# A change to a kernel

A Trainium2 kernel in raw Bass. Each change is traced through the code before it is run; then its result is given, and at the end why.

## The inputs

From the reference program:

~~~python
D_MODEL = 1024
BATCH = 1
SEQ = 256
DEPTH = 2
MLA_HEADS = 8
MLA_NOPE = 64
MLA_ROPE = 32
MLA_V = 64
Q_LORA = 384
KV_LORA = 256
ROPE_BASE = 10000.0
DSA_HEADS = 8
DSA_DIM = 64
IDX_HEADS = 8
IDX_DIM = 32
TOPK_MAX = 256
D_MIX = MLA_HEADS * MLA_V + DSA_HEADS * DSA_DIM
N_EXPERTS = 16
N_GROUPS = 4
EXPERTS_PER_GROUP = N_EXPERTS // N_GROUPS
TOP_K_EXPERTS = 2
GROUP_SCORE_K = 2
D_FF_EXPERT = 512
ALPHA = (2.0 * DEPTH) ** 0.25
BETA = (8.0 * DEPTH) ** -0.25
Q_BLOCK = 128
LN_EPS = 1e-5
RMS_EPS = 1e-6
SPLIT_SIZES = (Q_LORA, KV_LORA, MLA_ROPE, DSA_HEADS * DSA_DIM, DSA_DIM, DSA_DIM,
               IDX_HEADS * IDX_DIM, IDX_DIM, IDX_HEADS)
SPLIT_POINTS = tuple(int(v) for v in np.cumsum(SPLIT_SIZES)[:-1])
IN_COLS = int(sum(SPLIT_SIZES))
DSA_V_START = int(sum(SPLIT_SIZES[:5]))
N_A_LAYERS = DEPTH // 2
N_B_LAYERS = DEPTH - N_A_LAYERS
HG_HEADS = 8
HG_DIM = D_MODEL // HG_HEADS
HG_CHUNK = 32
SW_Q_HEADS = 16
SW_KV_HEADS = 4
SW_WINDOW = 128
REL_BUCKETS = 32
def setup_inputs(seed=0):
    out = dict(first_inputs(seed))
    for name, value in second_inputs(seed + 1).items():
        if name != "x":
            out[name + "_2"] = value
    return out
def setup_inputs(seed=0):
    import zlib
    import numpy as np
    out = dict(_drawn_inputs(seed))
    spreads = {}
    factors = {'q_norm_g': 8.0,
     'kv_norm_g': 8.0,
     'router_bias': 3.987,
     'hgrn_lb_logits_2': 4.801,
     'hgrn_gnorm_w_2': 30.892,
     'swa_sinks_2': 24.175,
     'rel_bias_2': 4.093,
     'ffn_conv_b_2': 8.0}
    for name, (base, spread) in spreads.items():
        noise = np.random.default_rng([zlib.crc32(name.encode()), seed]).standard_normal(out[name].shape)
        drawn = base * np.exp(spread * noise) if base else spread * noise
        out[name] = __import__('jax').numpy.asarray(drawn.astype(out[name].dtype))
    for name, factor in factors.items():
        out[name] = (out[name] * factor).astype(out[name].dtype)
    return out
~~~

## The kernel

This version passes the check below. Parts that the changes do not touch are left out, as marked.

~~~python
from contextlib import ExitStack
import numpy as np
import concourse.bass as bass
from concourse import mybir
from concourse.alu_op_type import AluOpType as ALU
F32 = mybir.dt.float32
F32R = mybir.dt.float32r
I32 = mybir.dt.int32
U32 = mybir.dt.uint32
ACT = mybir.ActivationFunctionType
AX = mybir.AxisListType
P = 128
T = 256
NT = T // P
D = 1024
KD = D // P
DEPTH = 2
# ... lines 18 to 21 left out
Q_LORA, KV_LORA, ROPE, HEADS, HD, IDX_HEADS, IDX_DIM = 384, 256, 32, 8, 64, 8, 32
# ... lines 23 to 39 left out
NK = sum(KEYS)
SLOPES = [2.0 ** (-8.0 * (h + 1) / HEADS) for h in range(HEADS)]
E, GROUPS, EPG, FF = 16, 4, 4, 512
CAP = 64
PAIRS = E // 2
MF = FF // P
HG_HEADS, HG_DIM = 8, 128
LEVELS = [1, 2, 4, 8, 16, 32, 64]
SWQ, SWKV, SWD = 16, 4, 64
# ... lines 49 to 53 left out
NSLOT = 12
EXTRA = 6
SLOT = 2048
RAW_SLOTS = 6
DOWN = GC // 2
# ... lines 59 to 64 left out
        self.place, self.before, self.step, self.turns = place, before, 0, 1
# ... lines 66 to 87 left out
def const_arrays():
    t = np.arange(T, dtype=np.float32)
    half = ROPE // 2
# ... lines 91 to 94 left out
    before = np.triu(np.ones((P, P), np.float32), 1)
# ... lines 96 to 131 left out
def plan():
    ring, banks = Ring(NSLOT + EXTRA), Ring(8)
    ring.size = RAW_SLOTS
# ... lines 135 to 139 left out
    def job(*name, bank=None):
        J[name] = banks.take(bank)
    plan_norm(job, 0, "in", False)
    job(0, "gains")
    for l in range(DEPTH):
# ... lines 145 to 150 left out
                  "q00", "q01", "q10", "q11", "krT", "kn0", "kn1", "kn2", "kn3", "v0", "v1", "qT0", "qT1", "qT2", "qT3"]:
            job(l, n)
        plan_heads(job, l, 2 * HEADS)
# ... lines 154 to 161 stand in the diff
                    load((l, f"{m}{e}{i}p{p}"), ("quarter_used", 2 * (PAIRS * l + p) + q + 1, 0) if q < 2 else (l, ("Hg", "Hu")[q - 2] + str(p)), places.pop(0))
            for i in range(2):
                for e in range(2):
                    load((l, f"w{e}{i}p{p}"), (l, f"Y1{p}") if i else ("rows_used", PAIRS * l + p + 1, 0), places.pop(0))
        order.append(("overflow", l, [n for n in order[-12:]]))
        for n in range(4):
            job(l, f"G0{n}", bank=n % 2)
        for p in range(PAIRS + 1):
            if p < PAIRS:
                job(l, f"Hg{p}", bank=2)
                job(l, f"Hu{p}", bank=3)
            if p:
                for n, b in (("M00", 7), ("M01", 5), ("M10", 6), ("M11", 3)):
                    job(l, f"{n}{p - 1}", bank=b)
            if p < PAIRS:
                job(l, f"A{p}", bank=4)
                for n in range(4 if p % 2 and p < PAIRS - 1 else 0):
                    job(l, f"G{p // 2 + 1}{n}", bank=n % 2)
                job(l, f"ST{p}", bank=7)
                job(l, f"Y0{p}", bank=5)
                job(l, f"Y1{p}", bank=6)
# ... lines 183 to 263 left out
def build(nc, io, out):
    W, J, freed, order = plan()
    with ExitStack() as ctx:
        def sb(name, shape, dt=F32):
            return ctx.enter_context(nc.sbuf_tensor(name, shape, dt))
        sems = {}
        def sem(name):
            if name not in sems:
                sems[name] = ctx.enter_context(nc.semaphore(name))
            return sems[name]
        bank_full = [sem(f"bank_full{b}") for b in range(8)]
        bank_free = [sem(f"bank_free{b}") for b in range(8)]
        slot_full = [sem(f"slot_full{s}") for s in range(NSLOT + EXTRA)]
        bank = [ctx.enter_context(nc.psum_tensor(f"bank{b}", [P, 512], F32)) for b in range(8)]
        slots = [sb(f"slot{s}", [P, SLOT]) for s in range(RAW_SLOTS)]
        with ExitStack() as first_block:
            slots += [first_block.enter_context(nc.sbuf_tensor(f"slot{s}", [P, SLOT], F32)) for s in range(RAW_SLOTS, NSLOT)]
# ... lines 281 to 284 left out
        x_tok = sb("x_tok", [P, NT, D])
        res = sb("res", [P, NT, D])
        with ExitStack() as routed:
            onehot, tok_high = (routed.enter_context(nc.sbuf_tensor(*n, F32R)) for n in (("onehot", [P, NT, E * CAP]), ("tok_high", [P, NT, D])))
# ... lines 289 to 291 left out
        ln_gb = sb("ln_gb", [P, 2, D])
# ... lines 293 to 295 left out
        tables = sb("tables", [P, (len(LEVELS) + 1) * P])
        causal, negdist, before = tables[:, 0:NK], tables[:, NK:2 * NK], tables[:, 2 * NK:2 * NK + P]
# ... lines 298 to 303 stand in the diff
        ln_mv = sb("ln_mv", [P, NT, 2])
        ln_std = sb("ln_std", [P, NT])
# ... lines 306 to 311 left out
        pos = sb("pos", [P, CAP])
# ... lines 313 to 326 left out
        rounds = sb("rounds", [P, DEPTH], I32)
        slot_gates = sb("slot_gates", [P, PAIRS])
# ... lines 329 to 334 left out
        hidden = [("xe", KD, 4 * CAP), ("silu", FF), ("act", FF), ("actT", MF, 2 * CAP)]
        with ExitStack() as expert_stage:
            def stage(name, shape, dt=F32R):
                return expert_stage.enter_context(nc.sbuf_tensor(name, shape, dt))
            stage("under_hidden", [P, sum(int(np.prod(n[1:])) for n in hidden)], F32)
            tok_low = stage("tok_low", [P, NT, D])
# ... lines 341 to 366 left out
        def spread(tokens, t):
            return tokens[:, t, :].rearrange("p (h q c) -> p h c q", h=2, c=4)
        def grouped(tokens, t):
            return tokens[:, t, :].rearrange("p (h c q) -> p h c q", h=2, c=4)
# ... lines 371 to 377 left out
        G = carve([("qT", 8, T), ("kraw", 2, T), ("kR", SWKV, T), ("v", NT, T), ("prob", 6, NK)])
# ... lines 379 to 388 left out
        def loaded(eng, name, i=None):
            u = W[name]
            v = 16 * (u.before + 1)
            eng.wait_ge(slot_full[u.place], v if i is None else v + i * (16 * u.step))
            return u
        def reuse(pe, name, i=None):
            u = J[name]
            if u.before > 0:
                pe.wait_ge(bank_free[u.place], at(u, i))
            return bank[u.place]
        def done(ins, name):
            ins.then_inc(bank_full[J[name].place], 1)
# ... lines 401 to 405 left out
        def evacuated(eng, name, i=None):
            eng.wait_ge(bank_free[J[name].place], at(J[name], i, 1))
        class Chain:
            def __init__(self, eng, name):
                self.eng, self.sem, self.n, self.base = eng, sem(name), 0, None
            def __call__(self, ins):
                self.n += 1
                ins.then_inc(self.sem, 1)
                self.eng.wait_ge(self.sem, self.n if self.base is None else self.base + self.n)
# ... lines 415 to 417 left out
        def more_rounds(eng, l):
            eng.wait_ge(sem("rounds_ready"), l + 1)
            return eng.value_load(rounds[0:1, l:l + 1], min_val=0, max_val=T // CAP - 1)
# ... lines 421 to 487 left out
        def _(sp):
            last, begun = {}, set()
            sp.dma_start(ident[:, :], io["c_ident"]).then_inc(sem("ident_in"), 16)
            for t in range(NT):
                sp.dma_start(x_tok[:, t, :], io["x"][0, P * t:P * (t + 1), :]).then_inc(sem(f"x_in{t}"), 16)
# ... lines 493 to 512 left out
            def overflow(l, body):
                n_rounds = more_rounds(sp, l)
                with sp.If(n_rounds > 0):
                    with sp.Fori(0, n_rounds) as r:
                        with sp.Fori(0, PAIRS) as p:
                            sp.wait_ge(over(l, "added"), r * PAIRS + p + 1)
                            for name in body:
                                for src, k, n in w_src(name, p):
                                    sp.dma_start(slot(W[name], k, n), rows_of(name, src, k)).then_inc(over(l, "loaded"), 16)
                    sp.wait_ge(over(l, "done"), 1)
# ... lines 523 to 535 left out
            for t in range(NT):
                sp.wait_ge(sem("ln_done"), norms - NT + t + 1)
                sp.dma_start(out[0, P * t:P * (t + 1), :], x_tok[:, t, :]).then_inc(sem("stored"), 16)
            sp.wait_ge(sem("stored"), 16 * NT)
        @block.gpsimd
        def _(pool):
            pool.memset(ones[:, :], 1.0).then_inc(sem("pool_set"), 1)
            pool.memset(eps[:, 0:1], LN_EPS).then_inc(sem("pool_set"), 1)
            pool.memset(eps[:, 1:2], RMS_EPS).then_inc(sem("pool_set"), 1)
# ... lines 545 to 549 left out
            def norm_rows(k, g, b):
                if k:
                    pool.wait_ge(sem("ln_done"), 2 * k)
                pool.dma_start(ln_gb[:, 0, :], g.unsqueeze(0).to_broadcast([P, D])).then_inc(sem("ln_rows"), 16)
                pool.dma_start(ln_gb[:, 1, :], b.unsqueeze(0).to_broadcast([P, D])).then_inc(sem("ln_rows"), 16)
# ... lines 555 to 588 left out
            pool.wait_ge(sem("ln_done"), 8)
# ... lines 590 to 622 left out
        def _(act):
# ... lines 624 to 632 left out
            def copy(dst, src):
                return nc.scalar.activation(dst, src, ACT.Copy)
# ... lines 635 to 640 left out
            def split_slot(l, name, n):
                raw = slot(loaded(act, (l, name)), KD, 256)
# ... lines 643 to 651 left out
            def std_of(k, t):
                act.wait_ge(sem("ln_moments"), 2 * k + t + 1)
                nc.scalar.activation(ln_std[:, t:t + 1], ln_mv[:, t, 1:2], ACT.Sqrt, bias=eps[:, 0:1]).then_inc(sem("ln_root"), 1)
            def norm_std(k):
                for t in range(NT):
                    std_of(k, t)
            def norm_and_transposed(l):
# ... lines 659 to 672 stand in the diff
                if j >= 4:
                    act.wait_ge(sem("out_used"), 4 * l + j - 3)
# ... lines 675 to 692 left out
            def mixer(l):
# ... lines 694 to 727 left out
                nc.scalar.activation(A["rstd"][:, 0, :], b[:, 0:T], ACT.Sqrt, bias=eps[:, 1:2], scale=1.0 / Q_LORA)
                drained(nc.scalar.activation(A["rstd"][:, 1, :], b[:, T:2 * T], ACT.Sqrt, bias=eps[:, 1:2], scale=1.0 / KV_LORA), (l, "ms"))
                for i, n in enumerate("de"):
# ... lines 731 to 749 left out
                for j in range(4, 8):
                    split_out(l, j)
            def experts(l):
                b = produced(act, (l, "logit"))
                drained(nc.scalar.activation(aff[:, :, :], b[:, 0:NT * E].rearrange("p (t e) -> p t e", t=NT), ACT.Sigmoid), (l, "logit"))
                def tokens(j, n):
                    b = produced(act, (l, f"G{j}{n}"))
                    drained(copy(B["xe"][:, 2 * n:2 * n + 2, :], b[:, :].rearrange("p (c n) -> p c n", c=2)), (l, f"G{j}{n}"))
                def pair(p):
                    b = produced(act, (l, f"Hg{p}"))
                    drained(nc.scalar.activation(B["silu"], b[:, :], ACT.Silu), (l, f"Hg{p}"))
                    b = produced(act, (l, f"A{p}"))
                    drained(copy(B["actT"], b[:, :].rearrange("p (c n) -> p c n", c=MF)), (l, f"A{p}"))
                    if p % 2 and p < PAIRS - 1:
                        for n in range(4):
                            tokens(p // 2 + 1, n)
                    b = produced(act, (l, f"ST{p}"))
                    for e in range(2):
                        rows = slice(CAP * e, CAP * (e + 1))
                        copy(slot_gates[rows, p:p + 1], b[rows, T + 2 * p + e:T + 2 * p + e + 1])
                    drained(copy(onehotT[:, p % 2, :], b[:, 0:T]), (l, f"ST{p}"))
                    evacuated(act, (l, f"ST{p}"))
                    for g in range(2):
                        b = produced(act, (l, f"Y{g}{p}"))
                        nc.scalar.activation(y_high[:, 512 * g:512 * (g + 1)], b[:, :], ACT.Copy, scale=slot_gates[:, p:p + 1]).then_inc(sem("y_high"), 1)
                for n in range(4):
                    tokens(0, n)
                for p in range(PAIRS):
                    pair(p)
            def overflow(l):
                n_rounds = more_rounds(act, l)
                with act.If(n_rounds > 0):
                    with act.Fori(0, n_rounds) as r:
                        with act.Fori(0, PAIRS) as p:
                            n = r * PAIRS + p
                            act.wait_ge(over(l, "pe"), 5 * n + 1)
                            for g in range(2):
                                copy(B["xe"][:, 4 * g:4 * g + 4, 0:P], bank[g][:, :].rearrange("p (c n) -> p c n", c=4))
                            copy(B["sgp"], bank[6][:, 0:T]).then_inc(over(l, "act"), 1)
                            act.wait_ge(over(l, "pe"), 5 * n + 2)
                            nc.scalar.activation(B["silu"], bank[2][:, :], ACT.Silu).then_inc(over(l, "act"), 1)
                            act.wait_ge(over(l, "pe"), 5 * n + 3)
                            copy(B["actT"], bank[4][:, :].rearrange("p (c n) -> p c n", c=MF)).then_inc(over(l, "act"), 1)
                            act.wait_ge(over(l, "pe"), 5 * n + 4)
                            for g in range(2):
                                last = copy(B["y"][:, 512 * g:512 * (g + 1)], bank[5 + g][:, :])
                            last.then_inc(over(l, "act"), 1)
# ... lines 797 to 808 left out
            def recurrent():
                names = [f"h{n}{i}" for n in "qf" for i in range(4)]
                def split_rows(n):
                    u = loaded(act, (2, rows_name(n)))
                    for ab in range(2):
                        half = slice(SLOT // 2 * ab, SLOT // 2 * (ab + 1))
                        copy(flat(w_high[n % 2])[:, half], slots[u.place][:, half]).then_inc(sem("high_ready"), 1)
# ... lines 816 to 826 left out
                for i in range(4):
# ... lines 828 to 832 left out
                    drained(nc.scalar.activation(C["Pd"][:, 2 * i:2 * i + 2, :], b[:, :].rearrange("p (c n) -> p c n", c=2), ACT.Sigmoid), (2, f"hf{i}"))
# ... lines 834 to 852 left out
                for t in range(NT):
                    act.wait_ge(sem("head_sums"), t + 1)
                    sums = hsum[:, HG_HEADS * t:HG_HEADS * (t + 1)]
                    nc.scalar.activation(sums, sums, ACT.Sqrt, bias=eps[:, 1:2], scale=1.0 / HG_DIM).then_inc(sem("head_roots"), 1)
# ... lines 857 to 863 left out
            def split_down(l, i):
# ... lines 865 to 867 left out
                for k in range(2):
                    half = slice(SLOT // 2 * k, SLOT // 2 * (k + 1))
                    copy(flat(w_high[i % 2])[:, half], slots[u.place][:, half]).then_inc(sem("high_ready"), 1)
# ... lines 871 to 917 left out
            drained(copy(G["v"], b[:, :].rearrange("p (c n) -> p c n", c=2)), (3, "vv"))
            b = produced(act, (3, "kv0"))
            split_slot(3, names[2], KV_UNIT + 2)
            drained(copy(G["kraw"], b[:, :].rearrange("p (c n) -> p c n", c=2)), (3, "kv0"))
            for i in range(4):
# ... lines 923 to 925 left out
                drained(copy(G["qT"][:, 2 * i:2 * i + 2, :], b[:, :].rearrange("p (c n) -> p c n", c=2)), (3, f"sq{i}"))
                if i == 0:
                    for j in range(SWKV):
                        b = produced(act, (3, f"kR{j}"))
                        drained(copy(G["kR"][:, j, :], b[:, 0:T]), (3, f"kR{j}"))
# ... lines 931 to 938 left out
        def _(dve):
# ... lines 940 to 956 left out
                    dve.wait_ge(sem("ln_rows"), 32 * (k + 1))
# ... lines 958 to 986 left out
            def low_out(l, j):
                dve.wait_ge(sem("high_ready"), 2 * OUT_UNIT[l] + j + 1)
                V.tensor_tensor(ring_half(w_low, j), out_half(l, j), ring_half(w_high, j).bitcast(F32), ALU.subtract).then_inc(sem("split"), 1)
            def low_mix(l, j):
                b = produced(dve, (l, f"O{j}"))
                dve.wait_ge(sem("mix_high"), HEADS * l + j + 1)
                drained(V.tensor_tensor(x_low[:, j, :], b[:, 0:T], x_high[:, j, :].bitcast(F32), ALU.subtract), (l, f"O{j}"))
            def mixer(l):
# ... lines 995 to 1020 left out
                half = ROPE // 2
# ... lines 1022 to 1028 left out
                V.tensor_tensor(dst[:, :, NOPE + half:QK], dst[:, :, NOPE + half:QK], tmp[:, :, half:ROPE], ALU.add).then_inc(sem("kr_roped"), 1)
# ... lines 1030 to 1035 left out
                for t in range(NT):
                    q = A["q_tok"][:, t, :].rearrange("p (h n) -> p h n", h=HEADS)
                    x1, x2 = q[:, :, NOPE:NOPE + half], q[:, :, NOPE + half:QK]
                    rt = A["rt"][:, :, :].rearrange("p a b -> p (a b)").rearrange("p (j h n) -> p j h n", j=4, h=HEADS)
                    c = rope_cs[:, t:t + 1, 0:half].to_broadcast([P, HEADS, half])
                    s = rope_cs[:, t:t + 1, half:ROPE].to_broadcast([P, HEADS, half])
# ... lines 1042 to 1045 left out
                    V.tensor_tensor(x1, rt[:, 0], rt[:, 1], ALU.subtract)
# ... lines 1047 to 1058 left out
                for p in range(HEADS + 4):
# ... lines 1060 to 1066 left out
                    if 1 <= p <= HEADS:
                        reciprocals(l, p - 1)
                    if 2 <= p < HEADS + 2:
# ... lines 1070 to 1076 stand in the diff
                evacuated(dve, (l, "logit"))
                link(V.tensor_tensor(biased[:, :, :], aff[:, :, :], rbias[:, :].unsqueeze(1).to_broadcast([P, NT, E]), ALU.add))
                v = biased[:, :, :].rearrange("p t (g k) -> p (t g) k", g=GROUPS)
# ... lines 1080 to 1092 left out
                for t in range(NT):
                    last = V.tensor_scalar(chosen[:, t, :], gidx[:, :], bestf[:, t, 0:1], 1.0, ALU.is_equal, ALU.subtract)
# ... lines 1095 to 1103 left out
                dve.wait_ge(sem("chosen_ready"), l + 1)
                link(V.tensor_tensor(gates[:, :, :], aff[:, :, :], chosen[:, :, :], ALU.mult))
                link(V.tensor_reduce(wsum[:, :], gates[:, :, :], AX.X, ALU.add))
# ... lines 1107 to 1112 stand in the diff
                for first, n in ((0, 4), (4, E - 4)):
                    for t in range(NT):
                        last = V.tensor_tensor(onehot[:, t, CAP * first:CAP * (first + n)].rearrange("p (e s) -> p e s", e=n),
                                               rank[:, t, first:first + n].unsqueeze(2).to_broadcast([P, n, CAP]),
                                               pos[:, :].unsqueeze(1).to_broadcast([P, n, CAP]), ALU.is_equal)
                    last.then_inc(sem("slots_ready"), 1)
                evacuated(dve, (l, "rank"))
                link(V.tensor_scalar(most[:, 1:2], most[:, 0:1], float(CAP), None, ALU.is_gt))
                for r in range(2, T // CAP):
# ... lines 1122 to 1131 stand in the diff
                        for h in range(2):
                            b = produced(dve, (l, f"M{t}{h}{p}"))
                            r = res[:, t, 512 * h:512 * (h + 1)]
                            drained(V.tensor_tensor(r, r, b[:, :], ALU.add), (l, f"M{t}{h}{p}"))
                for p in range(PAIRS):
                    b = produced(dve, (l, f"Hu{p}"))
                    evacuated(dve, (l, f"Hg{p}"))
                    columns = "p (h q k) -> p h k q"
                    drained(V.tensor_tensor(B["act"].rearrange("p (h k q) -> p h k q", h=2, k=2), B["silu"].rearrange(columns, h=2, k=2),
                                            b[:, :].rearrange(columns, h=2, k=2), ALU.mult), (l, f"Hu{p}"))
                    if p:
                        add(p - 1)
                    for g in range(2):
                        c = slice(512 * g, 512 * (g + 1))
# ... lines 1146 to 1157 stand in the diff
                        V.tensor_scalar(rank[:, :, :], rank[:, :, :], float(CAP), None, ALU.subtract).then_inc(over(l, "ranked"), 1)
                        with dve.Fori(0, PAIRS) as p:
                            n = r * PAIRS + p
                            dve.wait_ge(over(l, "ranked"), r + 1)
                            two = bass.ds(2 * p, 2)
                            for t in range(NT):
                                last = V.tensor_tensor(B["S"][:, t, 0:P].rearrange("p (e s) -> p e s", e=2),
                                                       rank[:, t, two].unsqueeze(2).to_broadcast([P, 2, CAP]),
                                                       pos[:, :].unsqueeze(1).to_broadcast([P, 2, CAP]), ALU.is_equal)
                            last.then_inc(over(l, "slots"), 1)
                            dve.wait_ge(over(l, "slots"), 2 * n + 1)
                            for t in range(NT):
                                last = V.tensor_tensor(B["SG"][:, t, 0:P].rearrange("p (e s) -> p e s", e=2),
                                                       B["S"][:, t, 0:P].rearrange("p (e s) -> p e s", e=2),
                                                       gates[:, t, two].unsqueeze(2).to_broadcast([P, 2, CAP]), ALU.mult)
                            last.then_inc(over(l, "slots"), 1)
                            dve.wait_ge(over(l, "act"), 4 * n + 2)
                            columns = "p (h q k) -> p h k q"
                            V.tensor_tensor(B["act"].rearrange("p (h k q) -> p h k q", h=2, k=2), B["silu"].rearrange(columns, h=2, k=2),
                                            bank[3][:, :].rearrange(columns, h=2, k=2), ALU.mult).then_inc(over(l, "hidden"), 1)
                            dve.wait_ge(over(l, "pe"), 5 * n + 5)
                            for t in range(NT):
                                for h in range(2):
                                    y = res[:, t, 512 * h:512 * (h + 1)]
                                    last = V.tensor_tensor(y, y, bank[out_banks[2 * t + h]][:, :], ALU.add)
                            last.then_inc(over(l, "added"), 1)
                            dve.wait_ge(over(l, "added"), n + 2)
                    V.tensor_copy(most[:, 3:4], most[:, 0:1]).then_inc(over(l, "done"), 1)
# ... lines 1186 to 1195 stand in the diff
                    dve.wait_ge(sem("x_high_ready"), 4 * times_before + n + 1)
                    x = (slice(None), slice(4 * g, 4 * g + 4), slice(P * t, P * (t + 1)))
                    b = produced(dve, (l, f"{y}xT{t}{g}"))
                    drained(V.tensor_tensor(x_low[x], b[:, :].rearrange("p (c n) -> p c n", c=4), x_high[x].bitcast(F32), ALU.subtract), (l, f"{y}xT{t}{g}"))
            def low_slot(l, name, n):
                raw = slot(W[(l, name)], KD, 256)
                for ab in range(2):
                    dve.wait_ge(sem("high_ready"), 2 * n + ab + 1)
                    V.tensor_tensor(w_low[n % 2][:, ab, :, :], raw[:, :, P * ab:P * (ab + 1)], w_high[n % 2][:, ab, :, :].bitcast(F32), ALU.subtract)\
                        .then_inc(sem("split"), 1)
            def recurrent():
# ... lines 1207 to 1214 left out
                V.tensor_tensor(lb[:, 0:2, :], lb[:, 0:2, :], lb[:, 2:3, :].to_broadcast([P, 2, 8]), ALU.subtract).then_inc(sem("lb_shifted"), 1)
# ... lines 1216 to 1222 left out
                def low_rows(n):
                    u = W[(2, rows_name(n))]
                    for ab in range(2):
                        half = slice(SLOT // 2 * ab, SLOT // 2 * (ab + 1))
                        dve.wait_ge(sem("high_ready"), 2 * (HG_UNIT + 8 + n) + ab + 1)
                        V.tensor_tensor(flat(w_low[n % 2])[:, half], slots[u.place][:, half], flat(w_high[n % 2])[:, half].bitcast(F32), ALU.subtract)\
# ... lines 1229 to 1286 left out
            def low_down(l, i):
                raw = slots[W[(l, f"Fw{i}")].place]
                for k in range(2):
                    half = slice(SLOT // 2 * k, SLOT // 2 * (k + 1))
                    dve.wait_ge(sem("high_ready"), 2 * (FFN_UNIT[l] + 2 * STEPS + i) + k + 1)
                    V.tensor_tensor(flat(w_low[i % 2])[:, half], raw[:, half], flat(w_high[i % 2])[:, half].bitcast(F32), ALU.subtract).then_inc(sem("split"), 1)
                dve.wait_ge(sem("g_high"), (l - 2) * DOWN + i + 1)
                V.tensor_tensor(g_low[i % 2][:, :, :], F["gT"][:, 2 * i:2 * i + 2, :], g_high[i % 2][:, :, :].bitcast(F32), ALU.subtract).then_inc(sem("g_low"), 1)
# ... lines 1295 to 1372 left out
        def _(pe):
            mm = nc.tensor.matmul
# ... lines 1375 to 1378 left out
            def tok(t):
                return slice(P * t, P * (t + 1))
# ... lines 1381 to 1388 left out
            def heads(l, n, score, value, probs, probsT):
                for p in range(n // 2 + 3):
                    if p < n // 2:
                        bs = [reuse(pe, (l, f"S{2 * p + i}")) for i in range(2)]
# ... lines 1393 to 1423 left out
            def split_out(l):
                bs = [[reuse(pe, (l, f"y{t}{h}")) for h in range(2)] for t in range(NT)]
# ... lines 1426 to 1552 left out
            def route(l):
# ... lines 1554 to 1557 left out
                for t in range(NT):
                    for g in range(2):
                        pe.wait_ge(sem(("ln_half", "ln_done")[g]), 4 * l + t + 1)
                        b = reuse(pe, (l, f"yxT{t}{g}"))
                        for c in range(4):
                            last = nc.tensor.transpose(b[:, tok(c)], x_tok[:, t, tok(4 * g + c)], ident[:, :])
                        done(last, (l, f"yxT{t}{g}"))
                    for c in range(KD):
                        if c % 4 == 0:
                            evacuated(pe, (l, f"yxT{t}{c // 4}"))
                        last = mm(scores[:, E * t:E * (t + 1)], xT[:, c, tok(t)], router[:, c, :], start=(c == 0), stop=(c == KD - 1))
# ... lines 1569 to 1571 left out
                mm(b[:, 0:E], before, chosen[:, 0, :], start=True, stop=True)
                mm(b[:, E:2 * E], before, chosen[:, 1, :], start=True, stop=False)
                mm(b[:, E:2 * E], ones[:, :], chosen[:, 0, :], start=False, stop=True)
                done(product(b[:, 2 * E:3 * E], lambda c: ones[:, :], lambda c: chosen[:, c, :], NT), (l, "rank"))
            def gate_up(l, banks_gu, xe, names):
                for q, (m, half) in enumerate((m, half) for half in range(2) for m in "gu"):
                    ws = [slot(W[(l, f"{m}{e}{half}{names}")], 4, 512) for e in range(2)]
                    for c in range(4):
                        for e in range(2):
                            rows = slice(CAP * e, CAP * (e + 1))
                            last = mm(banks_gu["gu".index(m)][rows, :], xe[:, 4 * half + c, rows], ws[e][:, c, :],
# ... lines 1583 to 1590 stand in the diff
                                  start=(c == 0), stop=(c == MF - 1))
                    yield h, last
            def experts(l):
                def tokens(j, n):
                    b = reuse(pe, (l, f"G{j}{n}"))
                    for i in range(2):
                        parts = [(x, t) for t in range(NT) for x in (tok_high, tok_low)]
                        for k, (x, t) in enumerate(parts):
                            last = mm(b[:, T * i:T * (i + 1)], x[:, t, tok(2 * n + i)], onehot[:, t, 4 * CAP * j:4 * CAP * (j + 1)],
                                      start=(k == 0), stop=(k == len(parts) - 1))
                    done(last, (l, f"G{j}{n}"))
                def scatter(p):
                    evacuated(pe, (l, f"ST{p}"))
                    for t in range(NT):
                        for h in range(2):
                            b = reuse(pe, (l, f"M{t}{h}{p}"))
                            evacuated(pe, (l, f"Y{h}{p}"))
                            c = slice(512 * h, 512 * (h + 1))
                            mm(b[:, :], onehotT[:, p % 2, tok(t)], y_high[:, c], start=True, stop=False)
                            done(mm(b[:, :], onehotT[:, p % 2, tok(t)], y_low[:, c], start=False, stop=True), (l, f"M{t}{h}{p}"))
# ... lines 1611 to 1617 stand in the diff
                        loaded(pe, (l, f"g{e}0{names}"))
                    for q, last in gate_up(l, bs, B["xe"][:, :, P * (p % 2):P * (p % 2 + 1)], names):
                        if q < 2:
# ... lines 1621 to 1626 stand in the diff
                                loaded(pe, (l, f"{m}{e}{half}{names}"))
                    if p:
                        scatter(p - 1)
                    b = reuse(pe, (l, f"A{p}"))
                    evacuated(pe, (l, f"Hu{p}"))
                    for c in range(MF):
                        last = nc.tensor.transpose(b[:, tok(c)], B["act"][:, tok(c)], ident[:, :])
                    done(last, (l, f"A{p}"))
                    if p == 0:
                        pe.wait_ge(sem("slots_ready"), 2 * l + 2)
                        pe.wait_ge(sem("gates_ready"), l + 1)
                    if p % 2 and p < PAIRS - 1:
                        for n in range(4):
                            tokens(p // 2 + 1, n)
                    b = reuse(pe, (l, f"ST{p}"))
                    hot = [onehot[:, t, tok(p)].bitcast(F32) for t in range(NT)]
                    for t in range(NT):
                        nc.tensor.transpose(b[:, tok(t)], hot[t], ident[:, :])
                    for t in range(NT):
                        last = mm(b[:, T:T + E], hot[t], gates[:, t, :], start=(t == 0), stop=(t == NT - 1))
# ... lines 1647 to 1661 stand in the diff
                    tokens(0, n)
                for p in range(PAIRS):
                    pair(p)
                scatter(PAIRS - 1)
            def overflow(l):
                n_rounds = more_rounds(pe, l)
                with pe.If(n_rounds > 0):
                    with pe.Fori(0, n_rounds) as r:
                        with pe.Fori(0, PAIRS) as p:
                            n = r * PAIRS + p
                            pe.wait_ge(over(l, "added"), n + 1)
                            pe.wait_ge(over(l, "slots"), 2 * n + 2)
                            for g in range(2):
                                for c in range(4):
                                    product(bank[g][:, tok(c)], lambda t: spread(x_tok, t)[:, g, c, :], lambda t: B["S"][:, t, 0:P], NT)
                            for t in range(NT):
                                last = nc.tensor.transpose(bank[6][:, tok(t)], B["SG"][:, t, 0:P], ident[:, :])
                            last.then_inc(over(l, "pe"), 1)
                            pe.wait_ge(over(l, "act"), 4 * n + 1)
                            pe.wait_ge(over(l, "loaded"), 16 * 12 * (n + 1))
                            for q, last in gate_up(l, [bank[2], bank[3]], B["xe"][:, :, 0:P], f"p{PAIRS - 1}"):
                                if q == 3:
                                    last.then_inc(over(l, "pe"), 1)
                            pe.wait_ge(over(l, "hidden"), n + 1)
                            for c in range(MF):
                                last = nc.tensor.transpose(bank[4][:, tok(c)], B["act"][:, tok(c)], ident[:, :])
                            last.then_inc(over(l, "pe"), 1)
                            pe.wait_ge(over(l, "act"), 4 * n + 3)
                            for c in range(MF):
                                for h, last in down(l, [bank[5], bank[6]], c, f"p{PAIRS - 1}"):
                                    pass
                            last.then_inc(over(l, "pe"), 1)
                            pe.wait_ge(over(l, "act"), 4 * n + 4)
                            for t in range(NT):
                                for h in range(2):
                                    last = mm(bank[out_banks[2 * t + h]][:, :], B["sgp"][:, tok(t)], B["y"][:, 512 * h:512 * (h + 1)], start=True, stop=True)
                            last.then_inc(over(l, "pe"), 1)
            for l in range(DEPTH):
# ... lines 1700 to 1703 left out
                transpose_x(l, "m", lambda t, g: pe.wait_ge(sem(("ln_half", "ln_done")[g]), 4 * l + 2 + t + 1))
# ... lines 1705 to 1789 left out
            def next_x(l, y, k):
                transpose_x(l, y, lambda t, g: pe.wait_ge(sem(("ln_half", "ln_done")[g]), 2 * k + t + 1))
# ... lines 1792 to 1794 left out
            def feed_forward(l):
# ... lines 1796 to 1812 left out
                bs = [[reuse(pe, (l, f"z{t}{h}")) for h in range(2)] for t in range(NT)]
                def unit(i, tiles, halves=range(2)):
# ... lines 1815 to 1817 left out
                    for k in range(2):
                        first, final = i == 0 and k == 0, i == DOWN - 1 and k == 1
# ... lines 1820 to 1843 left out
            transpose_x(2, "z", lambda t, g: pe.wait_ge(sem(("ln_half", "ln_done")[g]), 2 * 5 + t + 1))
# ... lines 1845 to 1887 left out
~~~

## The check

Each version is built for the chip and then run in the instruction-level simulator with its race detector on. The run must end, and the outputs must be finite and agree with the reference within bounds. A version can fail by a data race, a semaphore race, a deadlock, NaN or inf, wrong values, a read of memory that it has not written, or a refusal by the build. The simulator fills memory that was never written with NaN and refuses most reads of bytes that still belong to an earlier tile.

## Change 1, to the kernel above

~~~diff
--- before.py
+++ after.py
@@ -154,8 +154,9 @@
         for b, n in enumerate(("y00", "y01", "y10", "y11", "yxT00", "yxT01", "yxT10", "yxT11", "logit", "rank")):
             job(l, n, bank=b % 8)
         quarters = [(m, i) for i in range(2) for m in "gu"]
-        blocks = [(None, NSLOT, RAW_SLOTS)[n % 3] for n in range(12 * PAIRS // RAW_SLOTS - 1)] + [NSLOT]
-        places = [b if b is None else b + i for b in blocks for i in range(RAW_SLOTS)]
+        scratch, late = list(range(NSLOT, NSLOT + EXTRA)), list(range(RAW_SLOTS, NSLOT))
+        rounds = 12 * PAIRS // (NSLOT + EXTRA)
+        places = (4 * [None] + scratch + 2 * [None] + late) * rounds + scratch
         for p in range(PAIRS):
             for q, (m, i) in enumerate(quarters):
                 for e in range(2):
@@ -298,6 +299,7 @@
         levels = tables[:, :].bitcast(I32).rearrange("p (l t) -> p l t", t=P)
         rep = sb("rep", [P, 2, P])
         eps = sb("eps", [P, 2])
+        loaded_table = sb("loaded_table", [P, 1])
         gains = sb("gains", [P, 10])
         gain_rows = sb("gain_rows", [10, P])
         ln_stats = sb("ln_stats", [P, NT, 2, 6])
@@ -659,14 +661,18 @@
                 def half(t, g):
                     b = produced(act, (l, f"yxT{t}{g}"))
                     drained(copy(xT[:, 4 * g:4 * g + 4, P * t:P * (t + 1)], b[:, :].rearrange("p (c n) -> p c n", c=4)), (l, f"yxT{t}{g}"))
+                def high_rows(t):
+                    act.wait_ge(sem("ln_done"), 4 * l + t + 1)
+                    copy(grouped(tok_high, t), spread(x_tok, t)).then_inc(sem("tok_high"), 1)
                 std_of(2 * l, 0)
+                high_rows(0)
+                std_of(2 * l, 1)
+                nc.scalar.activation(loaded_table[:, :], eps[:, 0:1], ACT.Sigmoid)
                 half(0, 0)
-                std_of(2 * l, 1)
                 half(0, 1)
                 half(1, 0)
                 half(1, 1)
-                for t in range(NT):
-                    copy(grouped(tok_high, t), spread(x_tok, t)).then_inc(sem("tok_high"), 1)
+                high_rows(1)
             def split_out(l, j):
                 if j % 2 == 0:
                     loaded(act, (l, f"wo{j // 2}"))
@@ -1070,7 +1076,11 @@
                         copy_probs(l, p - 2, A["probT"])
                 for j in range(4, 8):
                     low_out(l, j)
+            def low_rows_of_tokens(l, t):
+                dve.wait_ge(sem("tok_high"), NT * l + t + 1)
+                V.tensor_tensor(grouped(tok_low, t), spread(x_tok, t), grouped(tok_high, t).bitcast(F32), ALU.subtract).then_inc(sem("tok_low"), 1)
             def route(l):
+                low_rows_of_tokens(l, 0)
                 if l == 0:
                     dve.wait_ge(sem("router_in"), 80)
                     dve.wait_ge(sem("pool_set2"), 1)
@@ -1107,6 +1117,7 @@
                 link(V.reciprocal(wsum[:, :], wsum[:, :]))
                 V.tensor_tensor(gates[:, :, :], gates[:, :, :], wsum[:, :].unsqueeze(2).to_broadcast([P, NT, E]), ALU.mult).then_inc(sem("gates_ready"), 1)
                 dve.wait_ge(sem("gates_ready"), l + 1)
+                low_rows_of_tokens(l, 1)
                 b = produced(dve, (l, "rank"))
                 link(V.scalar_tensor_tensor(rank[:, :, :], b[:, 0:NT * E].rearrange("p (t e) -> p t e", t=NT), 1.0, chosen[:, :, :], ALU.add, ALU.mult))
                 drained(V.tensor_reduce(most[:, 0:1], b[:, NT * E:NT * E + E], AX.X, ALU.max), (l, "rank"))
@@ -1122,10 +1133,6 @@
                     link(V.scalar_tensor_tensor(most[:, 1:2], most[:, 0:1], float(r * CAP), most[:, 1:2], ALU.is_gt, ALU.add))
                 V.tensor_copy(rounds[:, l:l + 1], most[:, 1:2]).then_inc(sem("rounds_ready"), 1)
                 link(V.tensor_scalar(res[:, :, :], x_tok[:, :, :], ALPHA, None, ALU.mult))
-            def low_rows_of_tokens(l):
-                for t in range(NT):
-                    dve.wait_ge(sem("tok_high"), NT * l + t + 1)
-                    V.tensor_tensor(grouped(tok_low, t), spread(x_tok, t), grouped(tok_high, t).bitcast(F32), ALU.subtract).then_inc(sem("tok_low"), 1)
             def experts(l):
                 def add(p):
                     for t in range(NT):
@@ -1146,12 +1153,13 @@
                         b = produced(dve, (l, f"Y{g}{p}"))
                         dve.wait_ge(sem("y_high"), 2 * (PAIRS * l + p) + g + 1)
                         drained(V.scalar_tensor_tensor(y_low[:, c], b[:, :], slot_gates[:, p:p + 1], y_high[:, c].bitcast(F32), ALU.mult, ALU.subtract), (l, f"Y{g}{p}"))
+                n_rounds = more_rounds(dve, l)
                 add(PAIRS - 1)
                 for t in range(NT):
                     for h in range(2):
                         evacuated(dve, (l, f"M{t}{h}{PAIRS - 1}"))
-            def overflow(l):
-                n_rounds = more_rounds(dve, l)
+                return n_rounds
+            def overflow(l, n_rounds):
                 with dve.If(n_rounds > 0):
                     V.tensor_copy(most[:, 2:3], most[:, 0:1]).then_inc(over(l, "added"), 1)
                     with dve.Fori(0, n_rounds) as r:
@@ -1186,10 +1194,8 @@
             for l in range(DEPTH):
                 mixer(l)
                 norm(2 * l, l, "y", True)
-                low_rows_of_tokens(l)
                 route(l)
-                experts(l)
-                overflow(l)
+                overflow(l, experts(l))
                 norm(2 * l + 1, l, "m", False)
             def low_tokens(l, y, times_before):
                 for n, (t, g) in enumerate((t, g) for t in range(NT) for g in range(2)):
@@ -1583,8 +1589,9 @@
                                       start=(half == 0 and c == 0), stop=(half == 1 and c == 3))
                         if c == 3:
                             yield q, last
-            def down(l, outs, c, names):
-                for h, out in enumerate(outs):
+            def down(l, outs, c, names, halves=(0, 1)):
+                for h in halves:
+                    out = outs[h]
                     for e in range(2):
                         rows = slice(CAP * e, CAP * (e + 1))
                         last = mm(out[rows, :], B["actT"][:, c, rows], slot(W[(l, f"w{e}{c // 2}{names}")], 2, 1024)[:, c % 2, 512 * h:512 * (h + 1)],
@@ -1611,7 +1618,7 @@
                 def pair(p):
                     names = f"p{p}"
                     if p % 2 == 0:
-                        for n in range(4):
+                        for n in range(2):
                             evacuated(pe, (l, f"G{p // 2}{n}"))
                     bs = [reuse(pe, (l, f"Hg{p}")), reuse(pe, (l, f"Hu{p}"))]
                     for e in range(2):
@@ -1621,6 +1628,9 @@
                             last.then_inc(sem("quarter_used"), 1)
                         else:
                             done(last, (l, ("Hg", "Hu")[q - 2] + str(p)))
+                        if q == 1 and p % 2 == 0:
+                            for n in range(2, 4):
+                                evacuated(pe, (l, f"G{p // 2}{n}"))
                         if q < 3:
                             m, half = "ugu"[q], (0, 1, 1)[q]
                             for e in range(2):
@@ -1647,15 +1657,19 @@
                     done(last, (l, f"ST{p}"))
                     evacuated(pe, (l, f"A{p}"))
                     bs = [reuse(pe, (l, f"Y{h}{p}")) for h in range(2)]
-                    for c in range(MF):
-                        if c % 2 == 0:
-                            for e in range(2):
-                                loaded(pe, (l, f"w{e}{c // 2}{names}"))
+                    for e in range(2):
+                        loaded(pe, (l, f"w{e}0{names}"))
+                    for c in range(2):
                         for h, last in down(l, bs, c, names):
-                            if c == MF - 1:
-                                done(last, (l, f"Y{h}{p}"))
-                        if c == 1:
-                            last.then_inc(sem("rows_used"), 1)
+                            pass
+                    last.then_inc(sem("rows_used"), 1)
+                    for e in range(2):
+                        loaded(pe, (l, f"w{e}1{names}"))
+                    for half in range(2):
+                        for c in range(2, MF):
+                            for h, last in down(l, bs, c, names, [half]):
+                                pass
+                        done(last, (l, f"Y{half}{p}"))
                 pe.wait_ge(sem("tok_low"), NT * (l + 1))
                 pe.wait_ge(sem("slots_ready"), 2 * l + 1)
                 for n in range(4):
~~~

### Trace

1. Hunks in order.
 - `plan`: `places` becomes 4 ring slots, 6 scratch (12..17), 2 ring, 6 late (6..11), repeated, then scratch.
 - A new SBUF tensor `loaded_table` [P,1].
 - ACT `norm_and_transposed`: `high_rows(0)` moves before `std_of(2 * l, 1)`, a dummy Sigmoid is added, and `high_rows(1)` goes last.
 - DVE: `low_rows_of_tokens` is split per tile, tile 0 opening `route` and tile 1 after `gates_ready`.
 - DVE: `more_rounds` moves before `add(PAIRS - 1)` and its value is passed to `overflow`.
 - PE `down`: gains `halves`.
 - PE `pair`: the waits for G2 and G3 of each group move after q == 1, and the down product is reordered on banks 5 and 6.

2. Slot counts. `rounds = 12 * 8 // 18` = 5, so `places` has 5*18 + 6 = 96 entries, and 8 pairs pop 12 each = 96. The ring takes 6*5 = 30 places per layer. The old list had blocks 0, 3, 6, 9, 12 as None, also 30, so the ring position after a layer is unchanged. Load n reuses the slot of load n-18 up to load 89. The tail 90..95 reuses loads 76..81, which are pair 6's q2 (76, 77), q3 (78, 79) and w0 (80, 81). Pair 7's loads are 84..89 on slots 6..11 and 90..95 on 12..17. That is the same twelve slots as before, so `order[-12:]`, the overflow reload and the `p7` names keep their meaning.

3. Can the in-order SP queue deadlock on this order? Load 90 (pair 7, q3, e0) waits for Hg6; loads 92 and 93 wait for Hu6; loads 94 and 95 wait for `rows_used` of pair 6. PE produces all of these before it requires any of those loads for pair 7. In a middle trip, load 18 (pair 1, q3, e0) takes the slot of load 0, freed by `quarter_used` of pair 0. Load 28 (pair 2, q2, e0) takes the slot of load 10, a w1 of pair 0, freed by Y10. Each awaited event belongs to an earlier pair. Loads 10 and 11 now queue behind the first scratch loads, but they feed pair 0's down product, which follows the mixer whose end scratch presumably awaits. The SP lines with `begun` are left out; nothing printed keys on the old block shape.

4. ACT order. `high_rows(0)` does `act.wait_ge(sem("ln_done"), 4 * l + t + 1)`, value 4l+1, before `std_of(2 * l, 1)` increments `ln_root` a second time. Does DVE raise tile 0's `ln_done` without tile 1's root? In the old code ACT blocked in `half(0, 0)`, which follows PE's wait on `ln_half` 4l+1, before tile 1's root. So tile 0's first half was already independent of it. The second half of tile 0 is raised in left-out DVE lines. PE's consumption order `for t`, then `g`, with `("ln_half", "ln_done")[g]`, fits a tile-major loop, but the deciding line is not printed. This stays the main open point.

5. Does `high_rows` read finished data? It reads x_tok tile t after `ln_done` reaches 4l+t+1, so an explicit wait covers the norm's writes. For tile 1 the value 4l+2 is already implied by `half(1, 1)`. As for overwriting tok_high in layer 1, PE's last layer 0 reads are in `tokens(3, n)` at pair 5, and ACT waited for their banks in its own `tokens`. DVE's read of tok_high precedes those products through `pe.wait_ge(sem("tok_low"), NT * (l + 1))`. Ordered.

6. The dummy Sigmoid reads `eps[:, 0:1]`, which `std_of` has just used as its bias on the same engine, so the Pool write is known to be done. Input and output are [P,1] fp32 in SBUF, legal for ScalarE. Nothing reads `loaded_table`. The Trainium skill on ScalarE activation tables says that a function absent from the active set gives garbage, and that the compiler's back end places the loads. A Sigmoid between Sqrt and Copy therefore changes only load timing. The space is 4 bytes per partition plus any padding; the total cannot be formed.

7. DVE `low_rows_of_tokens(l, 0)` waits `tok_high` >= 2l+1, raised by ACT's `high_rows(0)`. Formerly that increment came after `half(1, 1)`, so a hidden ordering against mixer readers of tok_low's memory could have been lost. DVE has by then run the whole norm, which consumes y00..y11. PE's mixer matmuls are before those in its stream, and the Trainium skill on TensorE states that matmuls start and complete in program order. ACT is past its mixer too. So that memory is still quiet. In layer 1, PE's old tok_low reads preceded G results that DVE later depended on. The two inputs both start at partition 0, so the quadrant hang does not arise.

8. Tile 1 after `gates_ready` waits `tok_high` >= 2l+2, which needs PE's yxT11 and ACT's `half(1, 1)`, neither of which needs DVE's route. PE awaits `tok_low` 2(l+1) after its rank product, and DVE supplies it before consuming rank. No cycle. The subtraction reads x_tok before the next norm rewrites it on the same engine. The rank chain keeps its own `link` waits around the insertion.

9. `n_rounds = more_rounds(dve, l)` waits `rounds_ready` >= l+1, raised by DVE's own tensor_copy to `rounds` in `route`, long before. `rounds[:, l]` is not written again before the If, so the earlier load gives the same value. `overflow(l, experts(l))` evaluates `experts` first, which returns after `add(7)` and its evacuation waits.

10. G waits. `gate_up` runs q0 and q1 on half 0, reading `xe` chunks 0..3. Copies n = 0, 1 write chunks 2n..2n+1, hence 0..3. The waits for n = 2, 3 sit after the yield of q1 and before the generator resumes with half 1, which reads chunks 4..7. At p = 0, 2, 4, 6 the group is 0..3; odd pairs use the other columns of the same group, already waited for. Rewriting `xe` still comes after A of the odd pair. Covered.

11. Down product. c = 0, 1 run for both halves on w0; `last` is then h = 1, c = 1, e = 1, the final reader of w0, and raises `rows_used`. Next, half 0 runs c = 2, 3 and raises Y0, then half 1 raises Y1. The w1 slots are freed by Y1, now the last reader of w1. `start=(c == 0)` and `stop=(c == MF - 1)` apply once per bank and row half. Banks 5 and 6 are separate, and rows 0..63 and 64..127 are separate quadrants, so by the Trainium skill on PSUM no start clears another open sum. ACT reading bank 5 after Y0 while PE writes bank 6 does not collide. Overflow calls `down` with default halves and gets the old order.

12. Weighing. Every count, wait and accumulation group printed closes. The riskiest new access is ACT's early tok_high write from x_tok, closed by `act.wait_ge(sem("ln_done"), 4 * l + t + 1)`. The remaining doubt is whether the left-out DVE norm finishes tile 0 before asking for tile 1's root; if it did not, a deadlock would come first. The forecast is a pass.

Verdict before the run: it passes the check (chance of passing: 83 in 100).

### Result

The version failed with a data race.

~~~text
RaceCondition: Single-core race (core 0)
READ(ln_gb) without proper synchronization with prior op WRITE(tok_high) which is Activation instruction #107, but this READ is only synchronized with Activation instructions through #106.
Prior Instruction I-1269 : ACT Activation wait:S[ln_done]>=1 out=[dt.float32r@tok_high_set:[[2048, 128], [1, 1024]]] in=[dt.float32@x_tok_set:[[2048, 128], [512, 2], [1, 4], [4, 128]], 0, 1, 0] func=ActivationFunctionType.Copy  update:S[tok_high]++1
Current Instruction I-2864 : DVE TensorScalarPtr wait:S[ln_rows]>=32 out=[dt.float32@res_set+1024:[[2048, 128], [1, 1024]]] in=[dt.float32@res_set+1024:[[2048, 128], [1, 1024]], dt.float32@ln_mv_set+2:[[4, 128], [1, 1]], dt.float32@ln_gb_set:[[2048, 128], [1, 1024]]] op0=AluOpType.subtract reverse0=False op1=AluOpType.mult reverse1=False apply_transpose=False is_tensor_scalar_addr=False is_scalar_tensor_tensor=True is_tensor_tensor_scan=False negate_second_output=False  update:S[dve_chain]++1
~~~

## Trying a fix

The message sets ACT's write of `tok_high` tile 0, #107, waiting `ln_done` >= 1, against DVE's read of `ln_gb`, ordered only behind ACT #106. Offsets `res_set+1024` and `ln_mv_set+2` place the read in tile 1 of the first norm. `tok_high` is opened inside `routed`; `ln_gb` is allocated after that block, and the message shows their bytes overlap. The early `high_rows(0)`, waiting only for tile 0, can therefore overwrite gains that tile 1 still needs; the old copies followed `half(1, 1)`, hence both tiles. Both tiles' `ln_done`, 4l+2, must precede either copy. Raising the wait in place would deadlock, because tile 1 needs `std_of(2 * l, 1)`, queued behind it. So the copy moves after `half(0, 1)`, and both copies wait for `4 * l + NT`.

~~~diff
--- before.py
+++ after.py
@@ -663,12 +663,12 @@
                     drained(copy(xT[:, 4 * g:4 * g + 4, P * t:P * (t + 1)], b[:, :].rearrange("p (c n) -> p c n", c=4)), (l, f"yxT{t}{g}"))
                 def high_rows(t):
-                    act.wait_ge(sem("ln_done"), 4 * l + t + 1)
+                    act.wait_ge(sem("ln_done"), 4 * l + NT)
                     copy(grouped(tok_high, t), spread(x_tok, t)).then_inc(sem("tok_high"), 1)
                 std_of(2 * l, 0)
-                high_rows(0)
                 std_of(2 * l, 1)
                 nc.scalar.activation(loaded_table[:, :], eps[:, 0:1], ACT.Sigmoid)
                 half(0, 0)
                 half(0, 1)
+                high_rows(0)
                 half(1, 0)
                 half(1, 1)
~~~

Tile 1's last `ln_gb` read should precede its `ln_done`, so 4l+2 covers the shared bytes. Both roots are issued before that wait, and the norm needs neither `half` copy, so no cycle appears. The `tok_high` count and order stay. Following `half(0, 1)` also puts PE's mixer before DVE's early `tok_low` write. What remains is a hidden fault in the new slot order, whose `begun` lines are left out, or in another reuse of memory. A pass is likely. Chance of passing: 81 in 100.

The patched version passed the check.

The pass confirms that waiting for 4l+2 closes the reported race; no chip ran it. It cures the fault: both copies now follow both tiles' norm. ACT gives up copying tile 0's rows during tile 1's norm, and `half(1, 0)` queues behind that copy. Not proven separately: the need for the place after `half(0, 1)`. Nor is 4l+2 itself shown to be necessary: any wait ordered after tile 1's last use of the shared bytes would do. The try's "would deadlock" and the forecast's "the norm needs neither `half` copy" rest on left-out DVE lines, so both are only likely.

## Why change 1 failed

The deciding rule is that bytes may pass from one tensor name to another only when every read and write under the first use is ordered, directly or through other engines, before the first write under the second. It comes from memory being reused by scope, without any wait of its own. Before the change PE's transposes of tile 1 supplied the order implicitly. A chip would be exposed too: its engines run independently, so unsynchronised access to shared memory is a real hazard.

The trace in hindsight. Step 5 went wrong. It asked "Does `high_rows` read finished data?" and settled the source `x_tok`, then checked the destination only against users of the name `tok_high`. It assumed that this memory had no other owner. Step 7 did treat `tok_low`'s memory as shared, but the same question was not put to `tok_high`, which sits in the closed `with ExitStack() as routed:`. The next printed allocation is `ln_gb`.

The check available was to ask what the old place after `half(1, 1)` guaranteed, and to compare it with the new wait: for tile 0 the count had dropped by one, so anything sharing those bytes lost cover during tile 1's norm.

Step 12 picked the right access as riskiest, yet closed it with the very wait that, for tile 0, is one too small; its remaining doubt was a deadlock, which neither run reported. The slot counts of step 2 recount correctly.

To carry over. When a write is moved earlier into a buffer from an allocation scope that has closed, list the tensors that may share its bytes, and check that the new position and its waits still come after their last earlier reads and writes, as the old position did.
